# A change to a kernel

A Trainium2 kernel in Tile for eight cores. Each change is traced through the code before it is run; then its result is given, and at the end why.

## The inputs

From the reference program:

~~~python
D_MODEL = 1024
BATCH = 1
SEQ = 1024
DEPTH = 1
N_MEM = 256
D_MIX = D_MODEL
POOL_WIDTH = D_MIX // 4
POOL_WINDOWS = (2, 4, 8, 16)
POOL_GROUP = POOL_WIDTH // 4
CONV_WIDTH = D_MIX // 4
CONV_KSIZE = 31
NSA_WIDTH = D_MIX - POOL_WIDTH - CONV_WIDTH
HEAD_DIM = 64
N_HEADS = NSA_WIDTH // HEAD_DIM
N_KV = 2
Q_PER_KV = N_HEADS // N_KV
KV_WIDTH = N_KV * HEAD_DIM
CMP_LEN = 32
CMP_STRIDE = 16
CMP_HIDDEN = 256
SEL_BLOCK = 64
N_SELECT = 16
WINDOW = 512
Q_BLOCK = 128
N_BRANCH = 3
N_BUCKETS = 32
MAX_EXACT = 16
MAX_DISTANCE = 128
XA_HEADS = 4
XA_HEAD_DIM = D_MODEL // XA_HEADS
D_FF = 4 * D_MODEL
EPS = 1e-6
NEG_INF = -1e30
FORCE = 1e30
IN_SPLITS = (POOL_WIDTH, 2 * CONV_WIDTH, NSA_WIDTH, 6 * KV_WIDTH, N_HEADS * N_BRANCH)
D_IN = POOL_WIDTH + 2 * CONV_WIDTH + NSA_WIDTH + 6 * KV_WIDTH + N_HEADS * N_BRANCH
kernel_name = 'hybrid_pool_conformer_nsa_decoder'
~~~

The reference program's inputs, by name, type and shape, before any split over the cores:

~~~text
x: bfloat16 [1, 1024, 1024]
mem: bfloat16 [1, 256, 1024]
rel_bias: bfloat16 [32, 8]
mix_pre_g: bfloat16 [1, 1024]
mix_post_g: bfloat16 [1, 1024]
w_in: bfloat16 [1, 1024, 2072]
pool_w: bfloat16 [1, 4, 64, 64]
pool_scale: bfloat16 [1, 256]
conv_w: bfloat16 [1, 31, 256]
conv_b: bfloat16 [1, 256]
conv_ln_g: bfloat16 [1, 256]
conv_ln_b: bfloat16 [1, 256]
conv_pw: bfloat16 [1, 256, 256]
cmp_k_pos: bfloat16 [1, 32, 64]
cmp_k_w1: bfloat16 [1, 2048, 256]
cmp_k_w2: bfloat16 [1, 256, 64]
cmp_v_pos: bfloat16 [1, 32, 64]
cmp_v_w1: bfloat16 [1, 2048, 256]
cmp_v_w2: bfloat16 [1, 256, 64]
w_out: bfloat16 [1, 1024, 1024]
xa_pre_g: bfloat16 [1, 1024]
xa_post_g: bfloat16 [1, 1024]
mem_g: bfloat16 [1, 1024]
xa_wq: bfloat16 [1, 1024, 1024]
xa_wk: bfloat16 [1, 1024, 1024]
xa_wv: bfloat16 [1, 1024, 1024]
xa_wo: bfloat16 [1, 1024, 1024]
mlp_pre_g: bfloat16 [1, 1024]
mlp_post_g: bfloat16 [1, 1024]
mlp_w1: bfloat16 [1, 1024, 4096]
mlp_w2: bfloat16 [1, 4096, 1024]
~~~

## The kernel

This version passes the check below. Parts that the changes do not touch are left out, as marked.

~~~python
import contextlib
import itertools
import math
import numpy as np
import ml_dtypes
from concourse import bass, mybir
BF = mybir.dt.bfloat16
F32 = mybir.dt.float32
ACT = mybir.ActivationFunctionType
ALU = mybir.AluOpType
AX = mybir.AxisListType
NEG = -1e30
EPS = 1e-6
# ... lines 14 to 32 left out
def kernel(tc, ins, outs):
    nc = tc.nc
    bf16 = ml_dtypes.bfloat16
    P = 128
# ... lines 37 to 57 left out
    d_c33 = nc.inline_tensor(c33, name="kc33")
# ... lines 59 to 62 left out
    wrow = nc.dram_tensor("wrow", [8, 384], BF)
    g_ = lambda n: ins[n][0]
    x, mem, out = ins["x"][0], ins["mem"][0], outs[0][0]
    mm = nc.tensor.matmul
    tr = nc.tensor.transpose
    V, A, G, S = nc.vector, nc.scalar, nc.gpsimd, nc.sync
    with contextlib.ExitStack() as top:
        pid = S.partition_id()
# ... lines 71 to 79 stand in the diff
        def H_():
            turn[0] ^= 1
            return Hb[:, 512 * turn[0]:512 * turn[0] + 512]
        O_ = lambda: psO.tile([P, 512], F32, name="O")
        def GB_():
            return G_()[:].bitcast(BF)
        early = contextlib.ExitStack()
        ep = early.enter_context(tc.sbuf_pool(name="ep", bufs=1, side="right"))
        e2 = early.enter_context(tc.sbuf_pool(name="e2", bufs=2, side="right"))
        e3 = early.enter_context(tc.sbuf_pool(name="e3", bufs=3, side="right"))
# ... lines 90 to 103 stand in the diff
        prev = S.snap((pid + 7) % 8)
        S.dma_start(out=xh[:], in_=x.rearrange("(r q) d -> r q d", q=128)[bass.ds(prev, 1), 96:128, :].rearrange("a q d -> q (a d)"))
        w_in = g_("w_in").rearrange("(k p) n -> p k n", p=P)
        win_t = pw.tile([P, 8, 2072], BF, name="win_t")
        def load_w(c0, c1, k0=0, k1=8):
# ... lines 109 to 135 stand in the diff
            t = G_()
            for _ in range(n):
                mm(t[:, 0:512].rearrange("p (a b) -> p a b", a=4), lhsT=wz[:, 0:128], rhs=wz[:].unsqueeze(1).broadcast_to([P, 4, 128]), start=True, stop=True)
        def zero(t2d):
            G.memset(t2d.bitcast(F32), 0.0)
        kvall = ep.tile([P, 15, 512], BF, name="kvall")
        callt = ep.tile([P, 15, 16], BF, name="callt")
        mall = keep.tile([P, 8, 512], BF, name="mall")
        qpad = ep.tile([P, 8, 128], BF, name="qpad")
        kf = [ep.tile([P, 1024], BF, name=f"kf{g}") for g in range(2)]
        kw = [ep.tile([P, 640], BF, name=f"kw{g}") for g in range(2)]
        kc = [ep.tile([P, 64], BF, name=f"kc{g}") for g in range(2)]
        zero(kvall[:, 0:7, :].rearrange("p a b -> p (a b)"))
# ... lines 149 to 154 stand in the diff
            G.tensor_tensor(r[:], r[:], nhalf[0:parts, :], op=ALU.pow)
            return r
        junk = ep.tile([P, 1024], BF, name="junk")
        ssx = ep.tile([P, 1], F32, name="ssx")
        ssh = ep.tile([32, 1], F32, name="ssh")
        A.activation(junk[:], xo[:], ACT.Square, accum_out=ssx[:])
        A.activation(junk[0:32, :], xh[:], ACT.Square, accum_out=ssh[:])
        rx = rstd_of(ssx[:], 1024, ep, "rx")
        rh = rstd_of(ssh[:], 1024, ep, "rh", 32)
# ... lines 164 to 177 stand in the diff
        for i in range(2):
            tx = GB_()
            for k in range(4):
                kk = 4 * i + k
                tr(tx[:, 128 * k:128 * k + 128], xn[:, 128 * kk:128 * kk + 128], I)
            dst, src = hT[:, 4 * i:4 * i + 4, 32:160], tx[:, 0:512].rearrange("p (k t) -> p k t", t=128)
            if i == 0:
# ... lines 185 to 190 stand in the diff
            for s, c0 in enumerate((1536, 1792)):
                mm(kv[:, 128 * s:128 * s + 128], lhsT=win_t[:, k, c0:c0 + 128], rhs=hT[:, k, 32:160], start=(k == 0 and s == 0), stop=(k == 7 and s == 1))
            mm(kv[:, 512:768].rearrange("p (a b) -> p a b", a=2), lhsT=hT[:, k, 32:160],
               rhs=win_t[:, k, 1536:2048].rearrange("p (a b) -> p a b", a=2)[:, :, 128:256], start=(k == 0), stop=(k == 7))
        A.copy(kvs[:, 0:256], kv[:, 0:256])
        V.tensor_copy(kvs[:, 256:512], kv[:, 512:768])
        c1 = contextlib.ExitStack()
        cc = c1.enter_context(tc.collective(replica_groups=GRP, shared_outs=[kvall[:, 7:15, :], callt[:, 7:15, :], mall[:]], sems=3))
        def gather(dst, src, i):
            inc = cc.remote_dma_broadcast_einops(dst, src, remote_sem=cc.sems[i], repeat="R p f -> S p R f")
            cc.wait_inc(cc.sems[i], inc, acquire=[dst])
        gather(kvall[:, 7:15, :], kvs[:], 0)
        mark = ep.tile([1, 1], F32, name="mark")
        sent = G.memset(mark[:], 0.0)
        G.memset(qpad[64:65, 0:4, :], 1.0)
        G.memset(qpad[0:1, 4:8, :], 1.0)
        for g in range(2):
            zero(kw[g][:])
            zero(kc[g][:])
        zero(callt[:, 0:7, :].rearrange("p a b -> p (a b)"))
# ... lines 211 to 226 stand in the diff
        for k in range(8):
            tr(th[:, 32 * k:32 * k + 32], xhn[:, 128 * k:128 * k + 128], I[0:32, 0:32])
        V.tensor_copy(hT[:, :, 0:32], th[:, 0:256].rearrange("p (k t) -> p k t", t=32))
# ... lines 230 to 249 stand in the diff
        for b in range(2):
            S.dma_start(out=bdp[b][0:64, 0:64], in_=pw_[2 * b])
# ... lines 252 to 260 stand in the diff
        def tap(eng, i):
            b, t = divmod(i, 31)
            if eng is A:
                A.activation(diag[:, b, t, :], I, ACT.Copy, scale=vecT[:, i:i + 1])
            else:
                eng.tensor_scalar(diag[:, b, t, :], I, vecT[:, i:i + 1], None, op0=ALU.mult)
# ... lines 267 to 273 stand in the diff
        V.tensor_scalar(qpad[64:128, 4:8, :].rearrange("p a b -> p (a b)"), oq[64:128, 0:512], 0.125, None, op0=ALU.mult)
# ... lines 275 to 287 stand in the diff
        blk = ep.tile([P, 2, 16, 16], BF, name="blk")
        us = [ep.tile([P, 160], F32, name=f"u{b}") for b in range(2)]
        def compress_keys():
            okc = G_()
            for i in range(2):
                for k in range(8):
                    mm(okc[:, 160 * i:160 * i + 160], lhsT=win_t[:, k, 1280 + 128 * i:1408 + 128 * i], rhs=hT[:, k, :], start=(k == 0), stop=(k == 7))
                if i == 0:
                    yield
            okc3 = okc[:, 0:320].rearrange("p (i t) -> p i t", i=2)
            kcT = ep.tile([P, 2, 160], BF, name="kcT")
            kp = ep.tile([P, 2, 2, 160], BF, name="kp")
            A.copy(kcT[:], okc3)
            V.tensor_copy(kp[0:64, :, 0, :], okc3[0:64])
            V.tensor_copy(kp[64:128, :, 1, 0:159], okc3[64:128, :, 1:160])
            yield
            mm(okc[:, 512:832], lhsT=SW, rhs=kcT[:].rearrange("p i t -> p (i t)"), start=True, stop=True)
            okw3 = okc[:, 512:832].rearrange("p (i t) -> p i t", i=2)
            A.copy(kp[0:64, :, 1, :], okw3[0:64])
            V.tensor_copy(kp[64:128, :, 0, 0:159], okw3[64:128, :, 1:160])
            yield
            tp = GB_()
            tr(tp[:, 0:32], posr[:, :], I[0:32, 0:32])
            posT = ep.tile([P, 32], BF, name="posT")
            V.tensor_copy(posT[:], tp[:, 0:32])
            for i in range(2):
                for c8 in range(2):
                    o_ = 16 + 16 * c8
                    for g in range(2):
                        src = kp[:, i, g, o_:o_ + 128].rearrange("p (b c h) -> p c b h", c=8, h=2)[:, :, :, 0]
                        V.tensor_tensor(blk[:, i, 8 * c8:8 * c8 + 8, 8 * g:8 * g + 8], src,
                                        posT[:, 16 * i + 8 * c8:16 * i + 8 * c8 + 8].unsqueeze(2).broadcast_to([P, 8, 8]), op=ALU.add)
            yield
        def projections():
            pu = G_()
            for b in range(2):
                for k in range(8):
                    mm(pu[:, 160 * b:160 * b + 160], lhsT=win_t[:, k, 128 * b:128 * b + 128], rhs=hT[:, k, :], start=(k == 0), stop=(k == 7))
                A.copy(us[b][:], pu[:, 160 * b:160 * b + 160])
                yield
            for b in range(2):
                pa = G_()
                for hf, c0 in enumerate((256 + 128 * b, 512 + 128 * b)):
                    for k in range(8):
                        mm(pa[:, 160 * hf:160 * hf + 160], lhsT=win_t[:, k, c0:c0 + 128], rhs=hT[:, k, :], start=(k == 0), stop=(k == 7))
                    if hf == 0:
                        yield
                tg = e2.tile([P, 160], F32, name="tg")
                A.activation(tg[:], pa[:, 160:320], ACT.Tanh, scale=0.5)
                V.scalar_tensor_tensor(hc[:, b, :], tg[:], 1.0, pa[:, 0:160], op0=ALU.add, op1=ALU.mult)
                yield
        def compress():
            oh = G_()
            for i in range(2):
                for hh in range(2):
                    c0 = 32 * i + 16 * hh
                    for c in range(16):
                        mm(oh[:, c0:c0 + 16], lhsT=cw1[i][:, c, 128 * hh:128 * hh + 128], rhs=blk[:, i, c, :], start=(c == 0), stop=(c == 15))
                    yield
            z = ep.tile([P, 64], F32, name="z")
            z2 = ep.tile([P, 64], F32, name="z2")
            V.tensor_copy(z[:], oh[:, 0:64])
            V.tensor_tensor(z2[:], z[:], z[:], op=ALU.mult)
            V.tensor_scalar(z2[:], z2[:], 0.044715, 1.0, op0=ALU.mult, op1=ALU.add)
            V.tensor_tensor(z2[:], z2[:], z[:], op=ALU.mult)
            A.activation(z2[:], z2[:], ACT.Tanh, scale=math.sqrt(2 / math.pi))
            yield
            hid = ep.tile([P, 64], BF, name="hid")
            V.scalar_tensor_tensor(hid[:], z2[:], 1.0, z[:], op0=ALU.add, op1=ALU.mult)
            yield
            o = G_()
            for i in range(2):
                for g in range(2):
                    for hh in range(2):
                        c0 = 32 * i + 16 * hh + 8 * g
                        mm(o[64 * g:64 * g + 64, 8 * i:8 * i + 8], lhsT=cw2[i][:, hh, :], rhs=hid[:, c0:c0 + 8], start=(hh == 0), stop=(hh == 1))
            A.mul(cs[:], o[:, 0:16], 0.5)
            gather(callt[:, 7:15, :], cs[:], 1)
            yield
        def pool_mix():
            dfs = []
            for b in range(2):
                s = [us[b]]
                for i in range(2 + 2 * b):
                    d = 1 << i
                    n = ep.tile([P, 160], F32, name=f"s{i}")
                    lo = (2 << i) - 1
                    V.tensor_tensor(n[:, lo:160], s[-1][:, lo:160], s[-1][:, lo - d:160 - d], op=ALU.add)
                    s.append(n)
                mean = e2.tile([P, 128], F32, name="mean")
                V.tensor_tensor(mean[0:64, :], s[-2][0:64, 32:160], rc[0:64, b, :], op=ALU.mult)
                V.tensor_tensor(mean[64:128, :], s[-1][64:128, 32:160], rc[64:128, b, :], op=ALU.mult)
                df = e2.tile([P, 128], BF, name="df")
                V.tensor_tensor(df[:], mean[:], us[b][:, 32:160], op=ALU.subtract)
                dfs.append(df)
                yield
            op_ = G_()
            for b in range(2):
                mm(op_[:, 128 * b:128 * b + 128], lhsT=bdp[b][:], rhs=dfs[b][:], start=True, stop=True)
# ... lines 387 to 392 stand in the diff
                    mm(ocv[:, 128 * b:128 * b + 128], lhsT=hc[:, b, 2 + t:130 + t], rhs=diag[:, b, t, :], start=(t == 0), stop=False)
                    if t % 8 == 7:
                        yield
                mm(ocv[:, 128 * b:128 * b + 128], lhsT=onesr[:], rhs=cb[:, 128 * b:128 * b + 128], start=False, stop=True)
            st = ep.tile([P, 6], F32, name="st")
# ... lines 398 to 401 left out
            G.tensor_scalar(rl[:], mv[:, 1:2], 4.0 * EPS, None, op0=ALU.add)
            G.tensor_tensor(rl[:], rl[:], nhalf[:], op=ALU.pow)
            yield
            cv = e2.tile([P, 256], F32, name="cv")
            V.tensor_scalar(cv[:], ocv[:, 0:256], mv[:, 0:1], rl[:], op0=ALU.subtract, op1=ALU.mult)
            V.tensor_tensor(cv[:], cv[:], lng[:], op=ALU.mult)
            V.tensor_tensor(cv[:], cv[:], lnb[:], op=ALU.add)
            th2 = e2.tile([P, 256], F32, name="cv")
            A.activation(th2[:], cv[:], ACT.Tanh, scale=0.5)
            yield
            sl = ep.tile([P, 256], BF, name="sl")
            V.scalar_tensor_tensor(sl[:], th2[:], 1.0, cv[:], op0=ALU.add, op1=ALU.mult)
            yield
            tsl = GB_()
            for b in range(2):
                tr(tsl[:, 128 * b:128 * b + 128], sl[:, 128 * b:128 * b + 128], I)
            slT = ep.tile([P, 256], BF, name="slT")
            V.tensor_copy(slT[:], tsl[:, 0:256])
            yield
            opw = G_()
            for b in range(2):
                for k in range(2):
                    mm(opw[:, 128 * b:128 * b + 128], lhsT=pwt[:, k, 128 * b:128 * b + 128], rhs=slT[:, 128 * k:128 * k + 128], start=(k == 0), stop=(k == 1))
            A.mul(mixT[:, 2:4, :].rearrange("p a b -> p (a b)"), opw[:, 0:256], 0.5)
            yield
# ... lines 427 to 432 left out
        S.dma_start(out=lng[:], in_=ins["conv_ln_g"][0:1, :].broadcast_to([P, 256]))
        S.dma_start(out=lnb[:], in_=ins["conv_ln_b"][0:1, :].broadcast_to([P, 256]))
        pwt = ep.tile([P, 2, 256], BF, name="pwt")
        S.dma_start(out=pwt[:], in_=g_("conv_pw").rearrange("(k p) n -> p k n", p=P))
        S.dma_start(out=memt[:], in_=mem.rearrange("(a p) d -> p a d", p=P))
# ... lines 438 to 443 stand in the diff
                A.activation(junk[:], memt[:, a, :], ACT.Square, accum_out=ssm[:])
                rms.append(rstd_of(ssm[:], 1024, e2, "rm"))
                yield
            for a in range(2):
                mn = memt[:, a, :]
                V.tensor_scalar(mn, mn, rms[a][:], None, op0=ALU.mult)
                for hf in range(2):
                    yield
                    t = GB_()
                    for k in range(4):
                        kk = 4 * hf + k
                        tr(t[:, 128 * k:128 * k + 128], mn[:, 128 * kk:128 * kk + 128], I)
                    V.tensor_tensor(mT[:, 4 * hf:4 * hf + 4, 128 * a:128 * a + 128], t[:, 0:512].rearrange("p (k t) -> p k t", k=4),
                                    vecT[:, G_MEM + 4 * hf:G_MEM + 4 * hf + 4].unsqueeze(2).broadcast_to([P, 4, 128]), op=ALU.mult)
            yield
            om = G_()
            for k in range(8):
                mm(om[:, 0:256], lhsT=wkv[:, 0, k, :], rhs=mT[:, k, :], start=(k == 0), stop=(k == 7))
            A.copy(ms[:, 0:256], om[:, 0:256])
            yield
# ... lines 464 to 476 left out
        def wload2(n, pool=wbig):
            v = g_(n).rearrange("(k p) n -> p k n", p=P)
            return [wload(pool, v[:, 4 * i:4 * i + 4, :]) for i in range(2)]
        wout = wload2("w_out")
        gpost = []
        def load_post(n):
            t = keep.tile([P, 1024], BF, name=n)
            S.dma_start(out=t[:], in_=ins[n][0:1, :].broadcast_to([P, 1024]))
            gpost.append(t)
# ... lines 486 to 504 left out
        O = O_()
        ocs = ep.tile([P, 512], F32, name="ocs")
        class Unit:
# ... lines 508 to 532 left out
            def scale(self):
# ... lines 534 to 551 left out
        class CmpUnit:
# ... lines 553 to 580 left out
            def scale(self):
                G.tensor_tensor(rcp[:, 0, :], rcp[:, 0, :], gate[:, 0, :], op=ALU.mult)
                G.tensor_tensor(self.p[:], self.p[:], rcp[:, 0, :].unsqueeze(2).broadcast_to([P, 8, 64]), op=ALU.mult)
            def transposes(self):
                t = H_()
                p2 = self.p[:].rearrange("p h j -> p (h j)")
                for i in range(4):
                    tr(t[:, 128 * i:128 * i + 128], p2[:, 128 * i:128 * i + 128], I)
                self.pt = ep.tile([P, 512], BF, name="pct")
                V.tensor_copy(self.pt[:], t[:])
            def pv(self):
                o = G_()
                for h in range(8):
                    r = slice(64 * (h % 2), 64 * (h % 2) + 64)
                    c0 = 512 * (h % 2) + 64 * (h // 2)
                    mm(o[:, c0:c0 + 64], lhsT=self.pt[r, 128 * (h // 2):128 * (h // 2) + 128], rhs=self.vc[r, 64 * (h // 4):64 * (h // 4) + 64], start=True, stop=True)
                for hf in range(2):
                    A.copy(ocs[:].rearrange("p (a b d) -> p b a d", b=2, d=64)[:, hf], o[:, 512 * hf:512 * hf + 256].rearrange("p (a d) -> p a d", d=64))
        def half_out(g):
            V.tensor_tensor(onat[:, 256 * g:256 * g + 256], O[:, 256 * g:256 * g + 256], ocs[:, 256 * g:256 * g + 256], op=ALU.add)
            tt = H_()
            for i in range(2):
                tr(tt[:, 128 * i:128 * i + 128], onat[:, 256 * g + 128 * i:256 * g + 128 * i + 128], I)
            V.tensor_copy(mixT[:, 4 + 2 * g:6 + 2 * g, :].rearrange("p a b -> p (a b)"), tt[:, 0:256])
        units = [Unit(h, br) for h in range(8) for br in range(2)]
        for f, w in zip(units[0::2], units[1::2]):
# ... lines 607 to 613 stand in the diff
                at(0).score()
            if at(3):
                at(3).recip()
                at(3).scale()
            if at(1):
                at(1).rowmax()
            if at(2):
                at(2).exp()
            if at(4):
# ... lines 623 to 640 stand in the diff
        early.close()
        lp = top.enter_context(tc.sbuf_pool(name="lp", bufs=1, side="right", reuse_waits="tile"))
        lp2 = top.enter_context(tc.sbuf_pool(name="lp2", bufs=2, side="right", reuse_waits="tile"))
        load_post("mlp_post_g")
        w1s = wload(lp, g_("mlp_w1").rearrange("(k p) n -> p k n", p=P))
# ... lines 646 to 659 stand in the diff
            xb = lp.tile([P, 1024], BF, name="xb" + name)
            for i in range(4):
                c = slice(256 * i, 256 * i + 256)
                V.scalar_tensor_tensor(xb[:, c], yg[:, c], r[:], res[:, c], op0=ALU.mult, op1=ALU.add)
            return xb, yg, r
        def prestd(xf, name):
            jk = lp2.tile([P, 1024], BF, name="jk")
            ss = lp.tile([P, 1], F32, name="pss" + name)
            A.activation(jk[:], xf[:], ACT.Square, accum_out=ss[:])
# ... lines 669 to 675 stand in the diff
                for k in range(4):
                    kk = 4 * hf + k
                    dst, view = dst_of(kk)
                    src = view(t[:, 128 * k:128 * k + 128])
                    col = vecT[:, gcol + kk:gcol + kk + 1]
                    if kk % 2 == 0:
# ... lines 682 to 743 stand in the diff
            if h < 4:
                xa_soft(h)
            if 0 <= h - 1 < 4:
                xa_norm(h - 1)
            if 0 <= h - 2 < 4:
                xa_pv(h - 2)
            if 0 <= h - 3 < 4:
                xa_out(h - 3)
        xb, yg, r = postnorm(y, gpost[1], x1, "b")
        NQ = 4
# ... lines 754 to 759 stand in the diff
        oall = [oallt[TC * q:TC * q + TC] for q in range(NQ)]
        xo3 = lp.tile([P, 1024], BF, name="xo3")
        gp2 = gpost[2]
        x2 = lp.tile([P, 1024], F32, name="x2")
        def mlp(cc):
            for q in range(NQ):
# ... lines 766 to 810 stand in the diff
                V.tensor_copy(yr[:], o[:, 0:256])
# ... lines 812 to 845 stand in the diff
~~~

## The check

Each version is built for the chip and then run in the instruction-level simulator with its race detector on. The run must end, and the outputs must be finite and agree with the reference within bounds. A version can fail by a data race, a semaphore race, a deadlock, NaN or inf, wrong values, a read of memory that it has not written, or a refusal by the build. The simulator fills memory that was never written with NaN and refuses most reads of bytes that still belong to an earlier tile. Tile gives a tile its slot at its first write; tiles of one tag take their slots in the order in which the code first writes them, while other ready work may be reordered; a deadlock over slots is found when the kernel is built.

## Change 1, to the kernel above

~~~diff
--- before.py
+++ after.py
@@ -71,9 +71,10 @@
         pidv = V.partition_id()
         keep = top.enter_context(tc.sbuf_pool(name="keep", bufs=1))
         wbig = top.enter_context(tc.sbuf_pool(name="wbig", bufs=2))
-        psG = top.enter_context(tc.psum_pool(name="psG", bufs=3))
         psH = top.enter_context(tc.psum_pool(name="psH", bufs=1))
         psO = top.enter_context(tc.psum_pool(name="psO", bufs=1))
+        psGs = contextlib.ExitStack()
+        psG = psGs.enter_context(tc.psum_pool(name="psG", bufs=3))
         G_ = lambda: psG.tile([P, 1024], F32, name="G")
         Hb = psH.tile([P, 1024], BF, name="H")
         turn = [0]
@@ -90,14 +91,11 @@
         e4 = early.enter_context(tc.sbuf_pool(name="e4", bufs=4, side="right"))
         pws = contextlib.ExitStack()
         pw = pws.enter_context(tc.sbuf_pool(name="pw", bufs=1))
+        gB = pw.tile([P, 1024], BF, name="gB")
+        A.dma_start(out=gB[:], in_=ins["mix_pre_g"][0:1, :].broadcast_to([P, 1024]))
         cst = keep.tile([P, 512], BF, name="cst")
         A.dma_start(out=cst[:], in_=d_c128[:, :])
         I, J, M3, SW = (cst[:, 128 * i:128 * i + 128] for i in range(4))
-        gB = pw.tile([P, 1024], BF, name="gB")
-        A.dma_start(out=gB[:], in_=ins["mix_pre_g"][0:1, :].broadcast_to([P, 1024]))
-        e33 = pw.tile([33, 384 + 17 * 128], BF, name="e33")
-        A.dma_start(out=e33[:], in_=d_c33[:, :])
-        rb = ep.tile([33, 8], BF, name="rb")
         xo = keep.tile([P, 1024], BF, name="xo")
         xh = pw.tile([32, 1024], BF, name="xh")
         S.dma_start(out=xo[:], in_=x[bass.ds(pid * 128, 128), :])
@@ -109,27 +107,26 @@
             return S.dma_start(out=win_t[:, k0:k1, c0:c1], in_=w_in[:, k0:k1, c0:c1])
         load_w(1536, 2048, 0, 4)
         load_w(1536, 2048, 4, 8)
-        vec = pw.tile([88, 128], BF, name="vec")
+        e33 = pw.tile([33, 384 + 17 * 128], BF, name="e33")
+        A.dma_start(out=e33[:], in_=d_c33[:, :])
+        rb = ep.tile([33, 8], BF, name="rb")
+        vec = pw.tile([64, 128], BF, name="vec")
+        vec2 = ep.tile([24, 128], BF, name="vec2")
         cw = g_("conv_w")
-        S.dma_start(out=vec[0:31, :], in_=cw[:, 0:128])
-        S.dma_start(out=vec[31:62, :], in_=cw[:, 128:256])
-        S.dma_start(out=vec[62:64, :], in_=g_("pool_scale").rearrange("(a b) -> a b", b=128))
-        for i, n in enumerate(["xa_pre_g", "mem_g", "mlp_pre_g"]):
-            S.dma_start(out=vec[64 + 8 * i:72 + 8 * i, :], in_=g_(n).rearrange("(a b) -> a b", b=128))
-        CW, PSC, G_XA, G_MEM, G_MLP = 0, 62, 64, 72, 80
+        A.dma_start(out=vec[0:31, :], in_=cw[:, 0:128])
+        A.dma_start(out=vec[31:62, :], in_=cw[:, 128:256])
+        PSC, G_XA, G_MEM, G_MLP = 62, 64, 72, 80
         flag = ep.tile([P, 1], F32, name="flag")
+        load_w(768, 1280)
+        load_w(2048, 2072)
         S.dma_start(out=flag[:], in_=d_flag[bass.ds(pid, 1), :, :].rearrange("a p b -> p (a b)"))
-        for j in range(4):
-            for g in range(2):
-                c0, c1_ = 768 + 128 * j + 64 * g, 768 + 256 * g + 64 * j
-                S.dma_start(out=win_t[:, :, c0:c0 + 64], in_=w_in[:, :, c1_:c1_ + 64])
-        load_w(2048, 2072)
         wz = keep.tile([P, 128], BF, name="wz")
         V.memset(wz[:], 0.0)
         nhalf = keep.tile([P, 1], F32, name="nhalf")
         G.memset(nhalf[:], -0.5)
         G.memset(rb[:], NEG)
         A.dma_start(out=rb[0:32, :], in_=ins["rel_bias"][:, :])
+        A.dma_start(out=vec[62:64, :], in_=g_("pool_scale").rearrange("(a b) -> a b", b=128))
         warm = ep.tile([P, 1], F32, name="warm")
         A.activation(warm[:], nhalf[:], ACT.Exp)
         def spin(n):
@@ -149,6 +146,8 @@
         zero(kf[0][:])
         zero(kf[1][:])
         zero(qpad[:].rearrange("p a b -> p (a b)"))
+        biasc = ep.tile([P, 8, 64], BF, name="biasc")
+        zero(biasc[:].rearrange("p a b -> p (a b)"))
         def rstd_of(ss, n, pool, name, parts=P):
             r = pool.tile([parts, 1], F32, name=name)
             G.tensor_scalar(r[:], ss, 1.0 / n, EPS, op0=ALU.mult, op1=ALU.add)
@@ -164,14 +163,8 @@
         xn = pw.tile([P, 1024], BF, name="xn")
         xhn = pw.tile([32, 1024], BF, name="xhn")
         V.tensor_tensor(xn[:], xo[:], gB[:], op=ALU.mult)
-        spin(10)
-        vt = GB_()
-        tr(vt[:, 0:88], vec[:, :], I[0:88, 0:88])
+        spin(16)
         vecT = keep.tile([P, 88], F32, name="vecT")
-        V.tensor_copy(vecT[:], vt[:, 0:88])
-        cwT = ep.tile([P, 64], BF, name="cwT")
-        V.tensor_copy(cwT[:], vt[:, 0:64])
-        spin(3)
         for i in range(2):
             V.tensor_scalar(xn[:, 512 * i:512 * i + 512], xn[:, 512 * i:512 * i + 512], rx[:], None, op0=ALU.mult)
         hT = ep.tile([P, 8, 160], BF, name="hT")
@@ -185,6 +178,17 @@
                 V.tensor_copy(dst, src)
             else:
                 A.copy(dst, src)
+        vt = GB_()
+        tr(vt[:, 0:64], vec[:, :], I[0:64, 0:64])
+        V.tensor_copy(vecT[:, 0:64], vt[:, 0:64])
+        bw = G_()
+        mm(bw[0:8, 0:384], lhsT=rb[:, :], rhs=e33[:, 0:384], start=True, stop=True)
+        for j in range(17):
+            mm(bw[:, 512 + 8 * j:520 + 8 * j], lhsT=e33[:, 384 + 128 * j:512 + 128 * j], rhs=rb[:, :], start=True, stop=True)
+        wsb = ep.tile([8, 384], BF, name="wsb")
+        V.tensor_copy(wsb[:], bw[0:8, 0:384])
+        V.tensor_copy(biasc[:, :, 47:64], bw[:, 512:648].rearrange("p (j h) -> p h j", h=8))
+        S.dma_start(out=wrow[:, :], in_=wsb[:])
         kvs = ep.tile([P, 512], BF, name="kvs")
         kv = G_()
         for k in range(8):
@@ -211,16 +215,8 @@
         bdp = [ep.tile([P, 128], BF, name=f"bdp{b}") for b in range(2)]
         for b in range(2):
             zero(bdp[b][:])
-        biasc = ep.tile([P, 8, 64], BF, name="biasc")
-        zero(biasc[:].rearrange("p a b -> p (a b)"))
         onesr = ep.tile([1, 128], BF, name="onesr")
         G.memset(onesr[:], 2.0)
-        bw = G_()
-        mm(bw[0:8, 0:384], lhsT=rb[:, :], rhs=e33[:, 0:384], start=True, stop=True)
-        for j in range(17):
-            mm(bw[:, 512 + 8 * j:520 + 8 * j], lhsT=e33[:, 384 + 128 * j:512 + 128 * j], rhs=rb[:, :], start=True, stop=True)
-        wsb = ep.tile([8, 384], BF, name="wsb")
-        V.tensor_copy(wsb[:], bw[0:8, 0:384])
         V.tensor_tensor(xhn[:], xh[:], gB[0:32, :], op=ALU.mult)
         V.tensor_scalar(xhn[:], xhn[:], rh[:], flag[0:32, :], op0=ALU.mult, op1=ALU.mult)
         th = GB_()
@@ -230,20 +226,24 @@
         def after(dma, other):
             tc.add_manual_dep(dma.ins, other.ins.name, mybir.DependencyInfo(mybir.DependencyClass.Sync, mybir.DependencyReason.DATA), reason="queue order")
             return dma
-        after(S.dma_start(out=wrow[:, :], in_=wsb[:]), sent)
         for g, row in ((0, 64), (1, 0)):
             S.dma_start(out=kf[g][row:row + 1, :], in_=d_mtab[:, bass.ds(pid * 128, 1024)])
             S.dma_start(out=kw[g][row:row + 1, :], in_=d_mtab[:, bass.ds(pid * 128 + 384, 640)])
         near = ep.tile([P, 8, 256], BF, name="near")
-        S.dma_start(out=near[:], in_=bass.AP(wrow[:, :].tensor, 0, [[1, 128], [384, 8], [1, 256]]))
+        after(S.dma_start(out=near[:], in_=bass.AP(wrow[:, :].tensor, 0, [[1, 128], [384, 8], [1, 256]])), sent)
         load_w(1280, 1536)
         posr = ep.tile([32, 128], BF, name="posr")
         cw1 = [ep.tile([P, 16, 256], BF, name=f"cw1{i}") for i in range(2)]
         cw2 = [ep.tile([P, 2, 64], BF, name=f"cw2{i}") for i in range(2)]
+        for i, n in enumerate(("k", "v")):
+            S.dma_start(out=posr[16 * i:16 * i + 16, :], in_=g_(f"cmp_{n}_pos").rearrange("(a b) d -> a (b d)", b=2))
+        for i, n in enumerate(("k", "v")):
+            S.dma_start(out=cw1[i][:], in_=g_(f"cmp_{n}_w1").rearrange("(c p) n -> p c n", p=P))
+            S.dma_start(out=cw2[i][:], in_=g_(f"cmp_{n}_w2").rearrange("(c p) n -> p c n", p=P))
         load_w(0, 768, 0, 4)
         load_w(0, 768, 4, 8)
-        for i, n in enumerate(("k", "v")):
-            S.dma_start(out=posr[16 * i:16 * i + 16, :], in_=g_(f"cmp_{n}_pos").rearrange("(a b) d -> a (b d)", b=2))
+        for i, n in enumerate(["xa_pre_g", "mem_g", "mlp_pre_g"]):
+            S.dma_start(out=vec2[8 * i:8 * i + 8, :], in_=g_(n).rearrange("(a b) -> a b", b=128))
         rc = ep.tile([P, 2, 128], F32, name="rc")
         S.dma_start(out=rc[:].rearrange("p a b -> p (a b)"), in_=d_rc[bass.ds(pid, 1), :, :].rearrange("a p b -> p (a b)"))
         pw_ = g_("pool_w")
@@ -252,9 +252,6 @@
             S.dma_start(out=bdp[b][64:128, 64:128], in_=pw_[2 * b + 1])
         cb = ep.tile([1, 256], BF, name="cb")
         S.dma_start(out=cb[:], in_=ins["conv_b"][:, :])
-        for i, n in enumerate(("k", "v")):
-            S.dma_start(out=cw1[i][:], in_=g_(f"cmp_{n}_w1").rearrange("(c p) n -> p c n", p=P))
-            S.dma_start(out=cw2[i][:], in_=g_(f"cmp_{n}_w2").rearrange("(c p) n -> p c n", p=P))
         for g, row in ((0, 64), (1, 0)):
             S.dma_start(out=kc[g][row:row + 1, :], in_=d_ctab[:, bass.ds(pid * 8, 64)])
         diag = ep.tile([P, 2, 31, 128], BF, name="diag")
@@ -267,7 +264,9 @@
         oq = G_()
         for j in range(4):
             for k in range(8):
-                mm(oq[:, 128 * j:128 * j + 128], lhsT=win_t[:, k, 768 + 128 * j:896 + 128 * j], rhs=hT[:, k, 32:160], start=(k == 0), stop=(k == 7))
+                for g in range(2):
+                    c0 = 768 + 256 * g + 64 * j
+                    mm(oq[64 * g:64 * g + 64, 128 * j:128 * j + 128], lhsT=win_t[:, k, c0:c0 + 64], rhs=hT[:, k, 32:160], start=(k == 0), stop=(k == 7))
         for k in range(8):
             mm(oq[:, 512:536], lhsT=hT[:, k, 32:160], rhs=win_t[:, k, 2048:2072], start=(k == 0), stop=(k == 7))
         A.mul(qpad[0:64, 0:4, :].rearrange("p a b -> p (a b)"), oq[0:64, 0:512], 0.125)
@@ -275,13 +274,6 @@
         gate = ep.tile([P, 3, 8], F32, name="gate")
         A.activation(gate[:], oq[:, 512:536].rearrange("p (h b) -> p b h", b=3), ACT.Tanh, scale=0.5)
         V.tensor_scalar(gate[:], gate[:], 0.5, 0.5, op0=ALU.mult, op1=ALU.add)
-        V.tensor_copy(biasc[:, :, 47:64], bw[:, 512:648].rearrange("p (j h) -> p h j", h=8))
-        for i in range(0, 12):
-            tap(A, i)
-        for i in range(12, 22):
-            tap(G, i)
-        for i in range(22, 34):
-            tap(V, i)
         mixT = keep.tile([P, 8, 128], BF, name="mixT")
         hc = ep.tile([P, 2, 160], BF, name="hc")
         cs = ep.tile([P, 16], BF, name="cs")
@@ -387,6 +379,9 @@
                 A.activation(mixT[:, b, :], op_[:, 128 * b:128 * b + 128], ACT.Copy, scale=vecT[:, PSC + b:PSC + b + 1])
             yield
         def conv_mix():
+            for i in range(62):
+                tap((V, A, V, G, A)[i % 5], i)
+            yield
             ocv = G_()
             for b in range(2):
                 for t in range(31):
@@ -438,6 +433,9 @@
         S.dma_start(out=wkv[:, 0], in_=g_("xa_wk").rearrange("(k p) n -> p k n", p=P))
         S.dma_start(out=wkv[:, 1], in_=g_("xa_wv").rearrange("(k p) n -> p k n", p=P))
         def memkv():
+            vt = GB_()
+            tr(vt[:, 0:24], vec2[:, :], I[0:24, 0:24])
+            V.tensor_copy(vecT[:, 64:88], vt[:, 0:24])
             rms = []
             for a in range(2):
                 ssm = e2.tile([P, 1], F32, name="ssm")
@@ -607,7 +605,7 @@
             w.full = f
         units.append(CmpUnit())
         NU = len(units)
-        filler = itertools.chain(compress_keys(), projections(), pool_mix(), conv_mix(), compress(), memkv())
+        filler = itertools.chain(compress_keys(), compress(), projections(), pool_mix(), conv_mix(), memkv())
         for i in range(NU + 5):
             at = lambda d: units[i - d] if 0 <= i - d < NU else None
             if at(0):
@@ -623,18 +621,14 @@
                 at(4).transposes()
             if at(5):
                 at(5).pv()
-            taps = {0: (34, 40), 1: (40, 46), 2: (46, 52), 3: (52, 57), 4: (57, 62)}.get(i, (0, 0))
-            for j in range(*taps):
-                tap(A if j % 2 else V, j)
             for _ in range(3 if i < 14 else 1):
                 next(filler, None)
-            if i == 6:
-                pws.close()
-                wp = top.enter_context(tc.sbuf_pool(name="wp", bufs=4, reuse_waits="tile"))
-                wq = wload2("xa_wq", wp)
-                load_post("xa_post_g")
-                wo = wload2("xa_wo", wp)
         drain(filler)
+        pws.close()
+        wp = top.enter_context(tc.sbuf_pool(name="wp", bufs=4, reuse_waits="tile"))
+        wq = wload2("xa_wq", wp)
+        load_post("xa_post_g")
+        wo = wload2("xa_wo", wp)
         half_out(0)
         half_out(1)
         c1.close()
@@ -646,14 +640,22 @@
         w2t = lp.tile([P, 4096], BF, name="w2")
         w2s = w2t[:].rearrange("p (k n) -> p k n", k=4)
         S.dma_start(out=w2s, in_=g_("mlp_w2").rearrange("(k p) n -> p k n", p=P))
+        psGs.close()
+        psM = top.enter_context(tc.psum_pool(name="psM", bufs=6, reuse_waits="tile"))
+        M_ = lambda: psM.tile([P, 512], F32, name="M")
+        MB_ = lambda: M_()[:].bitcast(BF)
+        def spin(n, lhsT, rhs):
+            t = M_()
+            for _ in range(n):
+                mm(t[:], lhsT=lhsT, rhs=rhs, start=True, stop=True)
         def postnorm(s, g, res, name):
             jk = lp2.tile([P, 1024], BF, name="jk")
             ss = lp.tile([P, 2], F32, name="ss" + name)
             yg = lp2.tile([P, 1024], F32, name="yg")
             for i in range(2):
                 c = slice(512 * i, 512 * i + 512)
-                A.activation(jk[:, c], s[:, c], ACT.Square, scale=1.0 / 32, accum_out=ss[:, i:i + 1])
-                V.tensor_tensor(yg[:, c], s[:, c], g[:, c], op=ALU.mult)
+                A.activation(jk[:, c], s[i][:], ACT.Square, scale=1.0 / 32, accum_out=ss[:, i:i + 1])
+                V.tensor_tensor(yg[:, c], s[i][:], g[:, c], op=ALU.mult)
             r = lp.tile([P, 1], F32, name="r" + name)
             G.tensor_scalar(r[:], ss[:, 0:1], ss[:, 1:2], EPS, op0=ALU.add, op1=ALU.add)
             G.tensor_tensor(r[:], r[:], nhalf[:], op=ALU.pow)
@@ -669,7 +671,7 @@
             return rstd_of(ss[:], 1024, lp, "pr" + name)
         def scaled_transposes(xb, gcol, dst_of):
             for hf in range(2):
-                t = H_()
+                t = MB_()
                 for k in range(4):
                     kk = 4 * hf + k
                     tr(t[:, 128 * k:128 * k + 128], xb[:, 128 * kk:128 * kk + 128], I)
@@ -682,62 +684,72 @@
                         V.tensor_scalar(dst, src, col, None, op0=ALU.mult)
                     else:
                         A.activation(dst, src, ACT.Copy, scale=col)
-        s = G_()
+        s = [M_(), M_()]
+        for k in (0, 1, 2, 3, 4, 5):
+            for n in range(2):
+                mm(s[n][:], lhsT=mixT[:, k, :], rhs=wout[k // 4][:, k % 4, 512 * n:512 * n + 512], start=(k == 0), stop=False)
         for n in range(2):
-            for k in range(8):
-                mm(s[:, 512 * n:512 * n + 512], lhsT=mixT[:, k, :], rhs=wout[k // 4][:, k % 4, 512 * n:512 * n + 512], start=(k == 0), stop=(k == 7))
+            for k in (6, 7):
+                mm(s[n][:], lhsT=mixT[:, k, :], rhs=wout[k // 4][:, k % 4, 512 * n:512 * n + 512], start=False, stop=(k == 7))
         xb, yg, r = postnorm(s, gpost[0], xo, "a")
         xT = lp.tile([P, 8, 128], BF, name="xT")
         scaled_transposes(xb, G_XA, lambda k: (xT[:, k, :], lambda a: a))
+        oq = [M_(), M_()]
+        for k in range(8):
+            for j in range(8):
+                mm(oq[j // 4][:, 128 * (j % 4):128 * (j % 4) + 128], lhsT=wq[k // 4][:, k % 4, 128 * j:128 * j + 128], rhs=xT[:, k, :], start=(k == 0 and j % 4 == 0), stop=(k == 7 and j % 4 == 3))
+        spin(12, mixT[:, 7, :], wout[1][:, 3, 0:512])
         x1 = lp.tile([P, 1024], F32, name="x1")
         V.scalar_tensor_tensor(x1[:], yg[:], r[:], xo[:], op0=ALU.mult, op1=ALU.add)
         rq = prestd(x1, "a")
         nrq = lp.tile([P, 1], F32, name="nrq")
         G.tensor_scalar(nrq[:], rq[:], -1.0 / 16, None, op0=ALU.mult)
         G.tensor_scalar(rq[:], rq[:], 1.0 / 16, None, op0=ALU.mult)
-        oq = G_()
-        for k in range(8):
-            for j in range(8):
-                mm(oq[:, 128 * j:128 * j + 128], lhsT=wq[k // 4][:, k % 4, 128 * j:128 * j + 128], rhs=xT[:, k, :], start=(k == 0 and j % 4 == 0), stop=(k == 7 and j % 4 == 3))
         qx = lp.tile([P, 8, 128], BF, name="qx")
         qf = qx[:].rearrange("p a b -> p (a b)")
-        V.tensor_copy(qf[:, 0:256], oq[:, 0:256])
-        A.copy(qf[:, 256:512], oq[:, 256:512])
-        V.tensor_copy(qf[:, 512:768], oq[:, 512:768])
-        A.copy(qf[:, 768:1024], oq[:, 768:1024])
-        s = G_()
+        V.tensor_copy(qf[:, 0:256], oq[0][:, 0:256])
+        A.copy(qf[:, 256:512], oq[0][:, 256:512])
+        V.tensor_copy(qf[:, 512:768], oq[1][:, 0:256])
+        A.copy(qf[:, 768:1024], oq[1][:, 256:512])
         mx = lp.tile([P, 4], F32, name="mx")
         sx = lp.tile([P, 4], F32, name="sx")
         px = lp.tile([P, 1024], BF, name="px")
         pxT = lp.tile([P, 1024], BF, name="pxT")
         ox = lp.tile([P, 8, 128], BF, name="ox")
-        y = G_()
-        ov = G_()
+        xs, ov, y = {}, {}, []
         def xa_score(h):
+            if h % 2 == 0:
+                xs[h // 2] = M_()
             for k in range(2):
-                mm(s[:, 256 * h:256 * h + 256], lhsT=qx[:, 2 * h + k, :], rhs=mall[:, 2 * h + k, 0:256], start=(k == 0), stop=(k == 1))
+                mm(xs[h // 2][:, 256 * (h % 2):256 * (h % 2) + 256], lhsT=qx[:, 2 * h + k, :], rhs=mall[:, 2 * h + k, 0:256], start=(k == 0), stop=(k == 1))
         def xa_soft(h):
+            s = xs[h // 2][:, 256 * (h % 2):256 * (h % 2) + 256]
             c = slice(256 * h, 256 * h + 256)
-            V.tensor_reduce(mx[:, h:h + 1], s[:, c], axis=AX.X, op=ALU.max)
+            V.tensor_reduce(mx[:, h:h + 1], s, axis=AX.X, op=ALU.max)
             V.tensor_tensor(mx[:, h:h + 1], mx[:, h:h + 1], nrq[:], op=ALU.mult)
-            A.activation(px[:, c], s[:, c], ACT.Exp, bias=mx[:, h:h + 1], scale=rq[:], accum_out=sx[:, h:h + 1])
+            A.activation(px[:, c], s, ACT.Exp, bias=mx[:, h:h + 1], scale=rq[:], accum_out=sx[:, h:h + 1])
         def xa_norm(h):
             c = slice(256 * h, 256 * h + 256)
             V.reciprocal(sx[:, h:h + 1], sx[:, h:h + 1])
             V.tensor_scalar(px[:, c], px[:, c], sx[:, h:h + 1], None, op0=ALU.mult)
-            t = H_()
+            t = MB_()
             for i in range(2):
                 tr(t[:, 128 * i:128 * i + 128], px[:, 256 * h + 128 * i:256 * h + 128 * i + 128], I)
             V.tensor_copy(pxT[:, c], t[:, 0:256])
         def xa_pv(h):
+            if h % 2 == 0:
+                ov[h // 2] = M_()
+            o = ov[h // 2][:, 256 * (h % 2):256 * (h % 2) + 256]
             for b in range(2):
                 for a in range(2):
-                    mm(ov[:, 256 * h + 128 * b:256 * h + 128 * b + 128], lhsT=mall[:, 2 * h + b, 256 + 128 * a:384 + 128 * a], rhs=pxT[:, 256 * h + 128 * a:256 * h + 128 * a + 128], start=(a == 0), stop=(a == 1))
-            A.copy(ox[:, 2 * h:2 * h + 2, :].rearrange("p a b -> p (a b)"), ov[:, 256 * h:256 * h + 256])
+                    mm(o[:, 128 * b:128 * b + 128], lhsT=mall[:, 2 * h + b, 256 + 128 * a:384 + 128 * a], rhs=pxT[:, 256 * h + 128 * a:256 * h + 128 * a + 128], start=(a == 0), stop=(a == 1))
+            A.copy(ox[:, 2 * h:2 * h + 2, :].rearrange("p a b -> p (a b)"), o)
         def xa_out(h):
+            if h == 0:
+                y.extend([O_(), M_()])
             for k in (2 * h, 2 * h + 1):
                 for n in range(2):
-                    mm(y[:, 512 * n:512 * n + 512], lhsT=ox[:, k, :], rhs=wo[k // 4][:, k % 4, 512 * n:512 * n + 512], start=(k == 0), stop=(k == 7))
+                    mm(y[n][:], lhsT=ox[:, k, :], rhs=wo[k // 4][:, k % 4, 512 * n:512 * n + 512], start=(k == 0), stop=(k == 7))
         for h in range(4):
             xa_score(h)
         for h in range(7):
@@ -754,6 +766,7 @@
         TC = P // NQ
         xT2 = lp.tile([P, NQ, 8, TC], BF, name="xT2")
         scaled_transposes(xb, G_MLP, lambda k: (xT2[:, :, k, :], lambda a: a.rearrange("p (q t) -> p q t", q=NQ)))
+        spin(24, ox[:, 7, :], wo[1][:, 3, 0:512])
         xall = [lp.tile([P, 8, 8, TC], BF, name=f"xall{q}") for q in range(NQ)]
         yin = [lp.tile([P, 8, 8, TC], BF, name=f"yin{q}") for q in range(NQ)]
         oallt = lp.tile([P, 8, 1024], BF, name="oallt")
@@ -766,45 +779,36 @@
                 inc = cc.remote_dma_broadcast_einops(xall[q][:].rearrange("p r k t -> p r (k t)"), xT2[:, q].rearrange("p k t -> p (k t)"),
                                                      remote_sem=cc.sems[q], repeat="R p f -> S p R f")
                 cc.wait_inc(cc.sems[q], inc, acquire=[xall[q][:]])
-            V.scalar_tensor_tensor(x2[:], yg[:], r[:], x1[:], op0=ALU.mult, op1=ALU.add)
-            rm2 = prestd(x2, "b")
-            r2 = lp.tile([P, 1], F32, name="r2")
-            G.tensor_tensor(r2[:], rm2[:], rm2[:], op=ALU.mult)
-            r4 = lp.tile([P, 1], F32, name="r4")
-            G.tensor_tensor(r4[:], r2[:], r2[:], op=ALU.mult)
             def hidden(q):
                 h = lp2.tile([P, 4, 8 * TC], BF, name="hid")
-                s = G_()
-                for j in range(4):
-                    for k in range(8):
-                        mm(s[:, 256 * j:256 * j + 256], lhsT=w1s[:, k, 128 * j:128 * j + 128], rhs=xall[q][:, :, k, :], start=(k == 0), stop=(k == 7))
                 for i in range(2):
-                    d = h[:, 2 * i:2 * i + 2, :].rearrange("p a b -> p (a b)")
-                    rr = lp2.tile([P, 512], F32, name="rr")
-                    A.activation(rr[:], s[:, 512 * i:512 * i + 512], ACT.Relu)
-                    V.tensor_tensor(d, rr[:], rr[:], op=ALU.mult)
+                    s = M_()
+                    for j in range(2):
+                        for k in range(8):
+                            c0 = 256 * i + 128 * j
+                            mm(s[:, 256 * j:256 * j + 256], lhsT=w1s[:, k, c0:c0 + 128], rhs=xall[q][:, :, k, :], start=(k == 0), stop=(k == 7))
+                    V.scalar_tensor_tensor(h[:, 2 * i:2 * i + 2, :].rearrange("p a b -> p (a b)"), s[:], 0.0, s[:], op0=ALU.max, op1=ALU.mult)
                 return h
             def partial(q, h):
                 ys = lp2.tile([P, 8, 8, TC], BF, name="ys")
-                for hf in range(2):
-                    o = G_()
-                    for c in range(4):
-                        ct = 4 * hf + c
+                for c2 in range(4):
+                    o = M_()
+                    for c in range(2):
+                        ct = 2 * c2 + c
                         for k in range(4):
                             mm(o[:, 256 * c:256 * c + 256], lhsT=w2s[:, k, 128 * ct:128 * ct + 128], rhs=h[:, k, :], start=(k == 0), stop=(k == 3))
-                        if c % 2:
-                            src = o[:, 256 * c - 256:256 * c + 256].rearrange("p (c r t) -> p r c t", c=2, r=8)
-                            dst = ys[:, :, ct - 1:ct + 1, :]
-                            if c == 3:
-                                V.tensor_copy(dst, src)
-                            else:
-                                A.copy(dst, src)
+                    src = o[:].rearrange("p (c r t) -> p r c t", c=2, r=8)
+                    dst = ys[:, :, 2 * c2:2 * c2 + 2, :]
+                    if c2 % 2:
+                        A.copy(dst, src)
+                    else:
+                        V.tensor_copy(dst, src)
                 inc = cc.remote_dma_broadcast_einops(yin[q][:].rearrange("p r c t -> p r (c t)"), ys[:].rearrange("p r c t -> p r (c t)"),
                                                      remote_sem=cc.sems[NQ + q], rearrange="R p S f -> S p R f")
                 cc.wait_inc(cc.sems[NQ + q], inc, acquire=[yin[q][:]])
             def finish(q):
                 rows = slice(TC * q, TC * q + TC)
-                o = O_()
+                o = M_()
                 for r_ in range(8):
                     mm(o[:, 0:256], lhsT=I, rhs=yin[q][:, r_].rearrange("p c t -> p (c t)"), start=(r_ == 0), stop=(r_ == 7))
                 yr = lp2.tile([P, 256], BF, name="yr")
@@ -812,34 +816,40 @@
                 jk = lp2.tile([P, 1024], BF, name="jk")
                 ss = lp2.tile([P, 2], F32, name="ssq")
                 yg = lp2.tile([P, 1024], F32, name="yg")
+                t = MB_()
+                for ct in range(8):
+                    tr(t[rows, 128 * ct:128 * ct + 128], yr[:, TC * ct:TC * ct + TC], I)
                 for hf in range(2):
-                    t = H_()
-                    for c in range(4):
-                        ct = 4 * hf + c
-                        tr(t[rows, 128 * c:128 * c + 128], yr[:, TC * ct:TC * ct + TC], I)
                     cs_ = slice(512 * hf, 512 * hf + 512)
-                    A.activation(jk[rows, cs_], t[rows, :], ACT.Square, scale=1.0 / 32, accum_out=ss[rows, hf:hf + 1])
-                    V.tensor_tensor(yg[rows, cs_], t[rows, :], gp2[rows, cs_], op=ALU.mult)
+                    A.activation(jk[rows, cs_], t[rows, cs_], ACT.Square, scale=1.0 / 32, accum_out=ss[rows, hf:hf + 1])
+                    V.tensor_tensor(yg[rows, cs_], t[rows, cs_], gp2[rows, cs_], op=ALU.mult)
                 r = lp2.tile([P, 1], F32, name="rfin")
-                G.tensor_scalar(r[rows, :], ss[rows, 0:1], ss[rows, 1:2], r4[rows, :], op0=ALU.add, op1=ALU.mult)
-                G.tensor_scalar(r[rows, :], r[rows, :], EPS, None, op0=ALU.add)
+                G.tensor_scalar(r[rows, :], ss[rows, 0:1], ss[rows, 1:2], er4[rows, :], op0=ALU.add, op1=ALU.add)
                 G.tensor_tensor(r[rows, :], r[rows, :], nhalf[rows, :], op=ALU.pow)
-                G.tensor_tensor(r[rows, :], r[rows, :], r2[rows, :], op=ALU.mult)
                 V.scalar_tensor_tensor(xo3[rows, :], yg[rows, :], r[rows, :], x2[rows, :], op0=ALU.mult, op1=ALU.add)
                 inc = cc.remote_dma_broadcast_einops(oall[q], xo3[rows, :], remote_sem=cc.sems[2 * NQ + q], repeat="R p f -> S p R f")
                 cc.wait_inc(cc.sems[2 * NQ + q], inc, acquire=[oall[q]])
                 S.dma_start(out=out.rearrange("(r q t) n -> q t r n", r=8, q=NQ)[q], in_=oall[q])
             h0 = hidden(0)
+            V.scalar_tensor_tensor(x2[:], yg[:], r[:], x1[:], op0=ALU.mult, op1=ALU.add)
+            jk = lp2.tile([P, 1024], BF, name="jk")
+            ms2 = lp.tile([P, 1], F32, name="ms2")
+            A.activation(jk[:], x2[:], ACT.Square, scale=1.0 / 32, accum_out=ms2[:])
+            er4 = lp.tile([P, 1], F32, name="er4")
+            G.tensor_scalar(ms2[:], ms2[:], EPS, None, op0=ALU.add)
+            G.tensor_tensor(er4[:], ms2[:], ms2[:], op=ALU.mult)
+            G.tensor_scalar(er4[:], er4[:], EPS, None, op0=ALU.mult)
             h1 = hidden(1)
             partial(0, h0)
             h2 = hidden(2)
             partial(1, h1)
-            finish(0)
             h3 = hidden(3)
             partial(2, h2)
+            finish(0)
+            partial(3, h3)
             finish(1)
-            partial(3, h3)
             finish(2)
+            spin(10, h3[:, 0, 0:128], h3[:, 0:2, :])
             finish(3)
         with tc.collective(replica_groups=GRP, shared_outs=[t_[:] for t_ in xall + yin] + [oallt[:]], sems=3 * NQ) as cc2:
             mlp(cc2)
~~~

### Trace

1. Hunks in order.
   - Pools: `psG` moves to its own stack `psGs`, opened after `psH` and `psO`.
   - Early loads: `gB`, `e33`, `rb` and `vec` are reordered. `vec` shrinks to 64 rows, and new `vec2` [24,128] holds the three gains. `win_t` columns 768:1280 are loaded unpermuted.
   - `biasc`, `bw`, `wsb` and the `wrow` store move earlier. `vecT` is filled in two parts, and `cwT` is dropped.
   - `near` carries the `sent` edge. The cmp loads move up.
   - Q projection: 64-column halves go to partitions 64g.
   - Taps: all 62 move into `conv_mix`. The filler order changes, and `pws.close()` moves after `drain(filler)`.
   - Tail: `psGs.close()`, then `psM` with six [P,512] slots and a new `spin`. `s`, `oq`, `xs`, `ov` and `y` are split by bank.
   - MLP: fused relu-square, `er4`, one-bank `partial`, one-bank transposes in `finish`, new issue order.

2. PSUM space. `psG` takes 3 × 4096 B = 6 banks; `psH` 1024 × 2 B = 1 bank; `psO` 512 × 4 B = 1 bank; total 8. `psG` is the last PSUM pool opened, so closing it frees the top six banks. `psM` takes 6 × 2048 B = 6 banks. The fit is exact again. `reuse_waits="tile"` asks for the per-tile waits on the reused banks.

3. Who writes `vecT` before each read? `V.tensor_copy(vecT[:, 0:64], vt[:, 0:64])` precedes the taps (0 to 61) and `PSC` (62, 63). `vec` rows 0:31, 31:62 and 62:64 are all loaded, so the transpose reads no unwritten row. Columns 64:88 come from `vec2` rows 0:24 at the start of `memkv`, ahead of `G_MEM` there and of `G_XA` and `G_MLP` after the drain. Closed.

4. Bias table. `zero(biasc...)` now precedes the copy into 47:64, so the zero does not erase it. `rb` is memset, then rows 0:32 are loaded, before `bw`. `S.dma_start(out=wrow[:, :], in_=wsb[:])` precedes the `near` load, which reads the same DRAM tensor; Tile's tracking supplies that wait. The `sent` edge now holds `near`, and nothing before `sent` needs `near`. No cycle arises.

5. Q projection. For j=0, k=0: g=0 reads columns 768:832 into partitions 0:64, and g=1 reads 1024:1088 into 64:128. For j=3, g=1, the columns are 1216:1280. The old permuted load put 768+256g+64j at 768+128j+64g, so the values are the same. Do the two interleaved groups clear each other's written-bits? The Trainium skill's PSUM page limits a first matmul's clear to one bank and the quadrants it writes. These are quadrants 0–1 and 2–3, so they stay independent. The next j starts only after k=7 of the previous j. Closed.

6. Filler order. `compress_keys` fills `blk`, then `compress` reads it; `projections` fills `us` and `hc` before `pool_mix` and `conv_mix`. `compress_keys` has four yields and `compress` seven, so the `callt` gather is sent by trip 3 or 4 of the unit loop, well before the last unit. In `conv_mix` tap 0 runs on V, 3 on G and 61 on A (61 % 5 = 1). G reads only `I` and `vecT` in SBUF. `win_t` is still read by `projections`, and `pws.close()` follows the drain. Closed.

7. Slots of tag M. In the cross-attention loop `xs[0]` and `xs[1]` come first. `xa_norm(0)` takes a third, `ov[0]` a fourth, and `y[1]` a later one. By `ov[1]` the live set is at most two scores, one transpose, two `ov` and `y[1]`: six. Every holder but `y[1]` is released by reads that do not wait on a later M tile, and the six slots suffice while `y[1]` stays held. `y[0]` takes the O slot after both `half_out` calls. No slot cycle.

8. Accumulation in M banks. `oq` starts only at k=0, j%4=0; the next three j values of that bank find cleared bits and overwrite, then add. `s` runs k=0 to 5 interleaved over two separate banks, then 6 and 7. `hidden` and `partial` finish one 256-column group before the next start clears the bits. Closed.

9. Final norm algebra. Old: r = r2/√(S·r4+EPS), with r2 = 1/(m+EPS) and r4 = r2². Multiplying through gives 1/√(S+EPS·(m+EPS)²), which is `er4`. `scale=1.0 / 32` squared over 1024 columns gives the mean. `er4` is written before any `finish` call.

10. `finish` transposes. `t` is one bank of 1024 bf16. For ct=7 the output is columns 896:1024 at rows 32q; q=3 starts at partition 96. Unit-step runs of even length that start on a 4-byte boundary, as these do, land correctly.

11. New order and `spin`. `hid` has two slots: `h2` is written after `partial(0, h0)`, `h3` after `partial(1, h1)`. The last `spin` reads `h3` before any reuse. Its rhs [P,2,256] against [P,512] is 512 columns, the same mix of ranks as `hidden`. x2 still reads postnorm's `yg`, before `finish(0)` takes that tag. Closed.

12. New operand of `hidden`: `V.scalar_tensor_tensor(h[...], s[:], 0.0, s[:], op0=ALU.max, op1=ALU.mult)` with `s = M_()`. Both tensor inputs are PSUM. Is that legal on VectorE? The Trainium skill's PSUM page allows a VectorE instruction at most one tensor input from PSUM; with two, the second reads as zeros and no error is raised. The removed code met this limit: `A.activation(rr[:], ...)` moved relu into SBUF before V squared it. `compress` likewise copies `oh` into `z` before `z*z`, and `half_out` adds PSUM `O` to SBUF `ocs`. In the new line the second operand has no SBUF copy.

13. Consequence, for q=0: max(s,0) × 0 = 0 over all 512 columns, for i=0 and i=1. `h0` is zero, `partial(0)` sends zeros, and `yr` is zero. S is 0, and `r` = 1/√er4 stays finite because `er4` holds EPS·(m+EPS)². `yg` is 0, so `xo3` = x2. The same happens for q=1, 2 and 3: the MLP branch vanishes from every output row. The values stay finite and wrong.

14. Ranking. No race, slot cycle or unwritten read appeared in steps 2 to 11. The one fault is step 12, which occurs on every schedule. Its stated behaviour is silent, so wrong values are the forecast; a build check on the two operands would show it earlier, but no printed line establishes one.

Verdict before the run: it gives wrong values (chance of passing: 36 in 100).

### Result

The version was refused by the build.

~~~text
AssertionError: scalar_tensor_tensor: in0 and in1 cannot both be in PSUM; an instruction reads at most one non-scalar input from PSUM (copy one to SBUF first)
~~~

## Trying a fix

Step 12 names this fault: in `hidden`, `in0` and `in1` of the message are both `s[:]`, the PSUM tile from `M_()`. A repair can supply an SBUF operand; `rr`, written by ScalarE's Relu as before the change, does so while keeping the one-bank halves.

~~~diff
--- before.py
+++ after.py
@@ -788,5 +788,7 @@
                             c0 = 256 * i + 128 * j
                             mm(s[:, 256 * j:256 * j + 256], lhsT=w1s[:, k, c0:c0 + 128], rhs=xall[q][:, :, k, :], start=(k == 0), stop=(k == 7))
-                    V.scalar_tensor_tensor(h[:, 2 * i:2 * i + 2, :].rearrange("p a b -> p (a b)"), s[:], 0.0, s[:], op0=ALU.max, op1=ALU.mult)
+                    rr = lp2.tile([P, 512], F32, name="rr")
+                    A.activation(rr[:], s[:], ACT.Relu)
+                    V.tensor_tensor(h[:, 2 * i:2 * i + 2, :].rearrange("p a b -> p (a b)"), rr[:], rr[:], op=ALU.mult)
                 return h
             def partial(q, h):
~~~

ScalarE becomes the only reader of `s`, and VectorE squares two SBUF operands that start in one quadrant. Two `rr` slots take 4 KiB per partition in `lp2`, as in the kernel that passed; each slot is freed by its square. The M slot is freed by the Relu, so no slot cycle appears. The remaining risk is a second fault, in the reordered tail or in an earlier hunk, since the build stopped inside `hidden` and nothing of the change was simulated. Chance of passing: 83 in 100.

The patched version passed the check.

The pass confirms that moving relu into SBUF clears the refusal, and that the reordered tail behind it holds no second fault for this check; the patched version was not run on a chip. The patch cures the fault. It gives up the fused relu-square on VectorE, one line of the change, for a ScalarE pass and an SBUF tile. The message allows another mend that keeps the fused instruction: a copy of `s` in SBUF for one of the two operands. It was not run. No hunk of change 1 was tested alone.

## Why change 1 failed

The deciding rule is in the message and, for VectorE, on the PSUM page of the Trainium skill: at most one tensor input may come from PSUM. The refusal of `s[:]` in both places shows that this build counts the same tile given twice as two. Before the change `A.activation(rr[:], ..., ACT.Relu)` protected these lines, because the product then read `rr` twice from SBUF.

On a chip. The build refuses this version, so no program exists and nothing reaches a chip.

The trace in hindsight. Step 12 quoted the right instruction and the right rule. The error is in steps 13 and 14. They took the skill page's account of a second operand read as zeros, which describes a chip already running the instruction, and carried it through to a vanished MLP branch, as if the build would let the operands through. Step 14 named a build check and set it aside because no printed line established one.

The check's own list includes "a refusal by the build", and the operand limit can be decided from the pool of `s` alone, before any value exists. A rule that can be decided from the operands' memories alone is one that a build can check, so a refusal deserved weight beside wrong values. Step 13's zeros were not run.

Step 6's counts hold: `compress_keys` has four yields, and `compress` has one after each of its four matmul groups, then three more, seven in all. At three advances a trip the gather is sent by the eleventh advance, in the fourth trip. The trace named no second fault, and the patched version passed.

To carry over. When an edit fuses a PSUM evacuation with the arithmetic after it, check which memory each tensor input of the VectorE instruction lies in. Two from PSUM, even the same tile twice, are refused by this build; a scalar operand does not count towards the limit.
